# A change to a kernel

A Trainium2 kernel in Tile. Each change is traced through the code before it is run; then its result is given, and at the end why.

## The inputs

From the reference program:

~~~python
D_MODEL = 1024
BATCH = 1
SEQ = 1024
DEPTH = 1
D_MIX = D_MODEL
M_HEADS = 4
M_DH = 96
M_W = M_HEADS * M_DH
M_CHUNK = 64
M_CONV = 4
A_HEADS = 6
A_KV = 2
A_DH = 64
A_W = A_HEADS * A_DH
A_KVW = A_KV * A_DH
WINDOW = 128
S_HEADS = 4
S_DH = 64
S_W = S_HEADS * S_DH
S_BLOCK = 128
EPS = 1e-6
SPLITS = (M_W, M_W, M_HEADS, M_HEADS, M_W,
          A_W, A_KVW, A_KVW, A_W,
          S_W, S_W, S_W, S_W)
N_IN = int(sum(SPLITS))
OFFSETS = tuple(int(o) for o in np.cumsum(SPLITS)[:-1])
N_META = 16
D_CONV = D_MODEL
CONV_WIDTH = 31
N_HEADS = 8
HEAD_DIM = 128
N_KV_HEADS = 2
N_IDX_HEADS = 8
IDX_DIM = 64
TOPK_MAX = 256
D_FF = 2816
FFN_CONV_WIDTH = 3
ROPE_THETA = 10000.0
Q_BLOCK = 128
META_BONUS = 1e30
COLS = (
    2 * D_CONV,
    N_HEADS * HEAD_DIM,
    N_KV_HEADS * HEAD_DIM,
    N_KV_HEADS * HEAD_DIM,
    N_IDX_HEADS * IDX_DIM,
    IDX_DIM,
    N_IDX_HEADS,
    2 * D_MODEL,
)
D_IN_PROJ = sum(COLS)
_drawn_inputs = setup_inputs
def setup_inputs(seed=0):
    out = dict(first_inputs(seed))
    for name, value in second_inputs(seed + 1).items():
        if name != "x":
            out[name + "_2"] = value
    return out
def setup_inputs(seed=0):
    import zlib
    import numpy as np
    out = dict(_drawn_inputs(seed))
    spreads = {}
    factors = {'g_post': 2.927,
     'm_conv_b': 6.033,
     'm_b_i': 64.0,
     'm_norm_g': 4.487,
     'm_skip': 6.975,
     'a_sinks': 41.068,
     'conv_ln_g_2': 2.883,
     'conv_ln_b_2': 23.974,
     'conv_dw_b_2': 8.0,
     'ffn_dw_b_2': 8.0}
    for name, (base, spread) in spreads.items():
        noise = np.random.default_rng([zlib.crc32(name.encode()), seed]).standard_normal(out[name].shape)
        drawn = base * np.exp(spread * noise) if base else spread * noise
        out[name] = __import__('jax').numpy.asarray(drawn.astype(out[name].dtype))
    for name, factor in factors.items():
        out[name] = (out[name] * factor).astype(out[name].dtype)
    return out
~~~

## The kernel

This version passes the check below. Parts that the changes do not touch are left out, as marked.

~~~python
from contextlib import ExitStack
import numpy as np
import concourse.bacc as _bacc
import concourse.bass as bass
import concourse.tile as tile
from concourse import mybir
from concourse._compat import with_exitstack
from concourse.bass_utils import run_bass_kernel_spmd
F32 = mybir.dt.float32
F32R = mybir.dt.float32r
BF16 = mybir.dt.bfloat16
U16 = mybir.dt.uint16
I32 = mybir.dt.int32
AF = mybir.ActivationFunctionType
OP = mybir.AluOpType
AX = mybir.AxisListType
PSUM = bass.MemoryType.PSUM
DRAM = bass.MemoryType.DRAM
P = 128
D = 1024
T = 1024
NM = 16
L = T + NM
EPS = 1e-6
BIG = 1e30
DFF = 2816
HT = 512
NU = 45
NT2 = 7
NHF = 6
NLT = 3
NSB = 11
NCV = 4
NDQ = 4
UW = 544
HW = (528, 512)
CH = ((0, 0, 264), (0, 264, 528), (1, 0, 256), (1, 256, 512))
WCOLS = 1056
A_PERM = [0, 3, 1, 4, 2, 5]
VEC = (
    ("c", 8), ("b_mod", 24), ("g_pre", 8), ("g_post", 8), ("m_conv_w", 12), ("m_conv_b", 3),
    ("m_norm_g", 3), ("m_skip", 3), ("m_b_i", 1), ("m_b_f", 1), ("a_sinks", 6),
    ("mix_norm_g", 8), ("conv_ln_g", 8), ("conv_ln_b", 8), ("conv_dw_w", 248), ("conv_dw_b", 8),
    ("ffn_norm_g", 8), ("ffn_dw_w", 132), ("ffn_dw_b", 44), ("final_norm_g", 8),
)
VOFF = {}
_o = 0
for _n, _w in VEC:
    VOFF[_n] = (_o, _w)
    _o += _w
NVEC = _o
def lay_features(v):
    return np.ascontiguousarray(v.reshape(-1, P).T)
def lay_taps(w):
    t, c = w.shape
    return np.ascontiguousarray(w.reshape(t, c // P, P).transpose(2, 1, 0).reshape(P, -1))
def lay_weight(w):
    k, n = w.shape
    return np.ascontiguousarray(w.reshape(k // P, P, n // P, P).transpose(2, 1, 0, 3))
def lay_moving(w, per):
    k, n = w.shape
    return np.ascontiguousarray(w.reshape(k // (P * per), per, P, n).transpose(0, 2, 1, 3))
def shape_constants():
    i = np.arange(P)
    r = i[:, None]
    c = i[None, :]
    ident = (r == c).astype(np.float32)
    ones = np.ones((P, P), np.float32)
    strict = np.where(c < r, 0.0, -BIG).astype(np.float32)
    tri_t = np.where(r <= c, 0.0, BIG).astype(np.float32)
    causal = np.where(c <= r, 0.0, -BIG).astype(np.float32)
    cap = np.where(c <= r, 3.4e38, -3.0e38).astype(np.float32)
    s = np.arange(2 * P)[None, :]
    rel = P + r - s
    band = (rel >= 0) & (rel < P)
    slopes = 2.0 ** (-8.0 * np.arange(1, 7) / 6)
    swa = [np.where(band, -(np.float32(slopes[h]) * rel.astype(np.float32)), -BIG) for h in range(6)]
    first = np.zeros((P, P), np.float32)
    first[:, 0:NM] = np.where(i[None, 0:NM] <= i[:, None] % NM, 0.0, -BIG)
    return np.ascontiguousarray(np.concatenate([ident, ones, strict, tri_t, causal, cap, first], 1)), \
        np.ascontiguousarray(np.stack(swa, 1).astype(np.float32))
def rope_tables():
    pos = np.arange(L, dtype=np.float32)
    out = []
    for half in (64, 32):
        inv = (10000.0 ** (-np.arange(half) / half)).astype(np.float32)
        ang = (pos[:, None] * inv[None, :]).astype(np.float32)
        cos, sin = np.cos(ang).T, np.sin(ang).T
        reps = P // (2 * half)
        out.append(np.concatenate([cos, cos] * reps, 0))
        out.append(np.concatenate([-sin, sin] * reps, 0))
    return np.ascontiguousarray(np.stack(out, 1).astype(np.float32))
class Kernel:
    def __init__(self, ctx, tc, io, out, dbg=None):
        self.ctx, self.tc, self.nc, self.io, self.out, self.dbg = ctx, tc, tc.nc, io, out, dbg
    def pool(self, name, bufs, space=None):
        kw = {} if space is None else {"space": space}
        return self.ctx.enter_context(self.tc.tile_pool(name=name, bufs=bufs, **kw))
    def setup(self):
        nc = self.nc
        self.cp = self.pool("cp", 1)
        self.wp = self.pool("wp", 1)
        self.up = self.pool("up", NU)
        self.pp = self.pool("pp", 1, PSUM)
        self.t2, self.stat = self.t2_main, self.tp
        self.dp = self.pool("dp", 1, DRAM)
        self.vec = self.cp.tile([P, NVEC], F32, name="vec")
        nc.sync.dma_start(self.vec, self.io["vec"])
        d = lambda n, shape: self.dp.tile(shape, F32, name=n)
        self.sgd, self.yd = d("sgd", [2, 8, P, HT]), d("yd", [2, 8, P, HT])
        self.sd = [d(f"sd{f}", [8, P, HW[f]]) for f in range(2)]
        self.qid, self.kd, self.qd = d("qid", [4, P, L]), d("kd", [2, P, L]), d("qd", [8, P, L])
        self.mkd = self.dp.tile([8, P, L], BF16, name="mkd")
        self.ud, self.mbd = (d(n, [8, P, L]) for n in ("ud", "mbd"))
        self.gd, self.cvd, self.od = d("gd", [16, P, L]), d("cvd", [8, P, L]), d("od", [8, P, L])
        self.h2, self.s2, self.h3 = {}, {}, {}
        self.bits = self.cp.tile([P, 33], I32, name="bits")
        nc.sync.dma_start(self.bits, self.io["bits"])
        self.cst = self.cp.tile([P, 7, P], F32, name="cst")
        nc.sync.dma_start(self.cst, self.io["cst"].rearrange("p (a b) -> p a b", b=P))
        self.ident, self.ones, self.strict, self.tri_t, self.causal, self.cap = (self.cst[:, i] for i in range(6))
    def v(self, name, j=0, n=1):
        o, w = VOFF[name]
        return self.vec[:, o + j:o + j + n]
    def unit(self, shape, dt=F32, name="u"):
        return self.up.tile(list(shape), dt, name=name, tag="unit", bufs=NU)
    def cv(self, n, name, dt=F32):
        return self.up.tile([P, UW], dt, name=name, tag="cv", bufs=NCV)[:, :n]
    def dq(self, n, name, dt=F32):
        w = UW if dt not in (BF16, U16) else 2 * UW
        return self.up.tile([P, w], dt, name=name, tag="dq", bufs=NDQ)[:, :n]
    def hf(self, n, name, dt=F32):
        return self.up.tile([P, 264], dt, name=name, tag="hf", bufs=NHF)[:, :n]
    def sb(self, n, name, dt=F32):
        return self.up.tile([P, UW], dt, name=name, tag="sb", bufs=NSB)[:, :n]
    def mm(self, n):
        t = self.pp.tile([P, 512], F32, name="mm", tag="mm", bufs=2)
        return t[:, :n]
    def sc(self, n=512):
        t = self.pp.tile([P, 512], F32, name="sc", tag="sc", bufs=2)
        return t[:, :n]
    def tp(self, n=512):
        t = self.pp.tile([P, 512], F32, name="tp", tag="tp", bufs=2)
        return t[:, :n]
    def ot(self, n=512):
        t = self.pp.tile([P, 512], F32, name="ot", tag="ot", bufs=2)
        return t[:, :n]
    def split(self, hi, lo, x, eng=None):
        self.nc.scalar.activation(hi, x, AF.Copy)
        (eng or self.nc.vector).tensor_sub(lo, x, hi.bitcast(F32))
    def load_w(self, dram, a, b, eng=None):
        raw, hi, lo = (
            self.wp.tile([P, WCOLS], dt, name=n, tag=n, bufs=bufs)[:, :a * b].rearrange("p (a b) -> p a b", b=b)
            for n, dt, bufs in (("wraw", F32, 2), ("whi", F32R, 3), ("wlo", F32R, 3)))
        self.nc.sync.dma_start(raw, dram)
        self.split(hi, lo, raw, eng or self.nc.gpsimd)
        return hi, lo
    def gemm(self, ps, w, xs, lo, hi):
        wh, wl = w
        n, last = 0, 3 * len(xs) - 1
        for k, (xh, xl) in enumerate(xs):
            for a, b in ((wh, xh), (wh, xl), (wl, xh)):
                self.nc.tensor.matmul(ps, a[:, k], b[:, lo:hi], start=n == 0, stop=n == last)
                n += 1
    def rsqrt(self, y, ms, t):
        nc = self.nc
        nc.scalar.activation(y, ms, AF.Ln)
        nc.scalar.activation(y, y, AF.Exp, scale=-0.5)
        nc.vector.tensor_tensor(t, y, y, op=OP.mult)
        nc.vector.scalar_tensor_tensor(t, t, -0.5, ms, op0=OP.mult, op1=OP.mult)
        nc.vector.scalar_tensor_tensor(y, t, 1.5, y, op0=OP.add, op1=OP.mult)
    def sigmoid(self, out, x):
        nc = self.nc
        nc.scalar.activation(out, x, AF.Exp, scale=-1.0)
        nc.scalar.activation(out, out, AF.Ln, bias=1.0)
        nc.scalar.activation(out, out, AF.Exp, scale=-1.0)
    def lt(self, n=512, name="lt", p=P):
        return self.up.tile([P, UW], F32, name=name, tag="lt", bufs=NLT)[:p, :n]
    def t2_main(self, n=512, name="t2", p=P):
        return self.up.tile([P, UW], F32, name=name, tag="t2", bufs=NT2)[:p, :n]
    def rstd(self, acc, count):
        nc = self.nc
        n = acc.shape[-1]
        y, t, ms = self.t2(n, "rs_y"), self.t2(n, "rs_t"), self.t2(n, "rs_ms")
        for o in range(0, n, 512):
            e = min(n, o + 512)
            ps = self.stat(e - o)
            nc.tensor.matmul(ps, self.ones, acc[:, o:e], start=True, stop=True)
            nc.vector.tensor_scalar(ms[:, o:e], ps, 1.0 / count, EPS, op0=OP.mult, op1=OP.add)
        self.rsqrt(y, ms, t)
        return y
    def sumsq(self, tiles):
        nc = self.nc
        acc = None
        for t in tiles:
            n = t.shape[-1]
            if acc is None:
                acc = self.t2(n, "ss_acc")
                nc.scalar.activation(acc, t, AF.Square)
            else:
                sq = self.t2(n, "ss_sq")
                nc.scalar.activation(sq, t, AF.Square)
                nc.vector.tensor_tensor(acc, acc, sq, op=OP.add)
        return acc
    def stream(self, src, n, name):
        for k in range(8):
            t = self.t2(n, name)
            self.nc.sync.dma_start(t, src(k))
            yield t
    def mod_part(self, g):
        nc = self.nc
        ps = self.tp(8)
        for j in range(8):
            for i in range(2):
                w = self.unit([P, 4, P], name="wmod")
                nc.sync.dma_start(w, self.io["w_mod"][8 * g + j][:, 4 * i:4 * i + 4])
                for k in range(4):
                    nc.tensor.matmul(ps[:, j:j + 1], w[:, k], self.ca[:, 4 * i + k:4 * i + k + 1],
                                     start=i + k == 0, stop=i + k == 4)
        nc.vector.tensor_tensor(self.mod[:, 8 * g:8 * g + 8], ps, self.v("b_mod", 8 * g, 8), op=OP.add)
    def x_in(self, f):
        return lambda k: self.io["xT"][k][:, HT * f:HT * f + HT]
    def norm_in(self, f):
        nc = self.nc
        if f == 0:
# ... lines 226 to 233 left out
            self.ga = self.cp.tile([P, 8], F32, name="ga")
# ... lines 235 to 251 left out
    def start(self):
        nc = self.nc
        nc.scalar.preload_act_table_set("natural_log_exp_and_others")
        self.ca = self.cp.tile([P, 8], F32, name="ca")
        self.sigmoid(self.ca, self.v("c", 0, 8))
        nc.vector.tensor_tensor(self.ca, self.ca, self.v("c", 0, 8), op=OP.mult)
        self.mod = self.cp.tile([P, 24], F32, name="mod")
        self.h = {}
        self.norm_in(0)
    def proj(self, f, j):
        w = self.load_w(self.io["w_in1"][j], 8, P)
        ps = self.mm(HT)
        self.gemm(ps, w, self.h[f], 0, HT)
        return ps
    def v_group(self, f, g, n, evac):
        nc = self.nc
        w = [self.load_w(self.io[f"w_v{g}"][i], 4, n) for i in range(2)]
        for b in range(4):
            ps = self.mm(n)
            m = 0
            s = slice(P * b, P * b + P)
# ... lines 273 to 278 left out
    def mlstm_in(self, f):
# ... lines 280 to 319 left out
        g["ift"] = self.mp.tile([P, 2, 4, 4], F32, name="ift", bufs=2)
# ... lines 321 to 325 left out
        def evac1(b, ps):
            nc.scalar.activation(g["v1"][b][:, 0:2, 0:96], ps[:, 0:192].rearrange("p (h e) -> p h e", h=2), AF.Copy)
            nc.vector.tensor_copy(flat[b][:, 194:258], ps[:, 192:256])
            nc.vector.tensor_copy(g["ift"][:, :, b], ps[:, 256:264].rearrange("p (g h) -> p g h", g=2))
        def evac2(b, ps):
            nc.vector.tensor_copy(flat[b][:, 258:290], ps[:, 0:32])
            nc.vector.tensor_copy(flat[b][:, 291:387], ps[:, 32:128])
            nc.scalar.activation(self.av[f][:, b], ps[:, 128:256], AF.Copy)
        self.v_group(f, 1, 264, evac1)
        self.v_group(f, 2, 256, evac2)
    def mlstm(self, f):
# ... lines 337 to 341 left out
        li, lf, b, a, cm, mt, wi, em, ws, tmp = (t[0:16, P * i:P * i + P] for t in pairs for i in range(2))
        ps = self.tp(256)
        nc.tensor.transpose(ps[0:16, 0:P], g["ift"][:, 0].rearrange("p c h -> p (c h)"), ident)
        nc.tensor.transpose(ps[0:16, P:2 * P], g["ift"][:, 1].rearrange("p c h -> p (c h)"), ident)
# ... lines 346 to 353 left out
        nc.vector.tensor_tensor_scan(cm, a, a, -3.0e38, op0=OP.max, op1=OP.bypass)
        pr = self.tp(64)
        nc.tensor.matmul(pr[0:1, 0:16], b[:, 127:128], ident[0:16, 0:16], start=True, stop=True)
        nc.tensor.matmul(pr[0:1, 16:32], cm[:, 127:128], ident[0:16, 0:16], start=True, stop=True)
        row = mp.tile([1, 6, 16], F32, name="g_row")
        nc.vector.tensor_copy(row[:, 0:2].rearrange("p a b -> p (a b)"), pr[0:1, 0:32])
        grow, arow, mnext, mprev, mlast, carry = (row[:, i] for i in range(6))
        mfin = mp.tile([1, 4], F32, name="g_mfin", bufs=2)
        for h in range(4):
            nc.vector.tensor_tensor_scan(mnext[:, h:16:4], arow[:, h:16:4], grow[:, h:16:4],
                                         self.mfin[:, h:h + 1] if f else 0.0, op0=OP.max, op1=OP.add)
        if f:
            nc.vector.tensor_copy(mprev[:, 0:4], self.mfin)
        else:
            nc.vector.memset(mprev[:, 0:4], 0.0)
        nc.vector.tensor_copy(mprev[:, 4:16], mnext[:, 0:12])
        nc.vector.tensor_copy(mfin, mnext[:, 12:16])
        self.mfin = mfin
        nc.vector.tensor_tensor(mlast, mprev, arow, op=OP.max)
        nc.vector.tensor_sub(carry, mprev, mlast)
        nc.scalar.activation(carry, carry, AF.Exp)
        pc = self.tp(64)
        nc.tensor.matmul(pc[0:16, 0:1], mprev, ones[0:1, 0:1], start=True, stop=True)
        nc.tensor.matmul(pc[0:16, 1:2], mlast, ones[0:1, 0:1], start=True, stop=True)
        nc.tensor.matmul(pc[0:96, 32:48], ones[0:1, 0:96], carry, start=True, stop=True)
        col = mp.tile([16, 2], F32, name="g_col")
        nc.vector.tensor_copy(col[:, 0:1], pc[0:16, 0:1])
        nc.vector.tensor_scalar(col[:, 1:2], pc[0:16, 1:2], -1.0, None, op0=OP.mult)
        carb = mp.tile([96, 16], F32, name="carb")
        nc.vector.tensor_copy(carb, pc[0:96, 32:48])
        nc.vector.tensor_scalar(mt, cm, col[:, 0:1], None, op0=OP.max)
        nc.scalar.activation(wi, mt, AF.Exp, scale=-1.0, bias=col[:, 0:1])
        nc.vector.tensor_tensor(tmp, b, mt, op=OP.add)
        nc.scalar.activation(em, tmp, AF.Exp, scale=-1.0)
        nc.scalar.activation(ws, a, AF.Exp, bias=col[:, 1:2])
        pt = self.tp(64)
        for i, t in enumerate((a, wi, em, ws)):
            nc.tensor.transpose(pt[:, 16 * i:16 * i + 16], t, ident[0:16, 0:16])
        tk = mp.tile([P, 4, 16], F32, name="g_tk")
        nc.vector.tensor_copy(tk.rearrange("p a b -> p (a b)"), pt)
        a_t, wi_t, em_t, ws_t = (tk[:, i] for i in range(4))
        num = []
        for c in range(4):
            ci = 4 * f + c
            r = slice(4 * c, 4 * c + 4)
            s = slice(P * c, P * c + P)
            qp, kp = self.sc(), self.sc()
            q3, k3 = (t[0:96].rearrange("p (h t) -> p h t", h=4) for t in (qp, kp))
            tok = self.tp(384).rearrange("p (h e) -> p h e", h=4)
            for h in range(4):
                nc.tensor.matmul(q3[:, h], wqk[0][:, h], cuh[h][:, s], start=True, stop=True)
            for h in range(4):
                nc.tensor.matmul(k3[:, h], wqk[1][:, h], cuh[h][:, s], start=True, stop=True)
            for h in range(4):
                nc.tensor.matmul(tok[:, h], cuh[h][:, s], wqk[1][:, h], start=True, stop=True)
            q = self.t2(512, "m_q", 96).rearrange("p (h t) -> p h t", h=4)
            k = self.t2(512, "m_k", 96).rearrange("p (h t) -> p h t", h=4)
            kt = self.t2(384, "m_kt").rearrange("p (h t) -> p h t", h=4)
            nc.scalar.activation(q, q3, AF.Copy, scale=96 ** -0.5)
            nc.vector.tensor_copy(k, k3)
            nc.scalar.activation(kt, tok, AF.Copy)
            mb = self.sc().rearrange("p (h t) -> p h t", h=4)
            for h in range(4):
                nc.tensor.matmul(mb[:, h], ident[0:16, 4 * c + h:4 * c + h + 1].to_broadcast([16, P]), mt,
                                 start=True, stop=True)
            w = self.t2(512, "m_w").rearrange("p (h t) -> p h t", h=4)
            for h in range(4):
                nc.vector.scalar_tensor_tensor(w[:, h], mb[:, h], a_t[:, 4 * c + h:4 * c + h + 1], self.tri_t,
                                               op0=OP.subtract, op1=OP.max)
            nc.scalar.activation(w, w, AF.Exp, scale=-1.0)
            st = self.sc().rearrange("p (h t) -> p h t", h=4)
            for h in range(4):
                nc.tensor.matmul(st[:, h], k[:, h], q[:, h], start=True, stop=True)
            nc.vector.tensor_tensor(w, st, w, op=OP.mult)
            v1 = g["v1"][c]
            nm = self.unit([P, 4, 97], name="num")
            num.append(nm)
            p2 = self.ot(388).rearrange("p (h e) -> p h e", h=4)
            for h in range(4):
                nc.tensor.matmul(p2[:, h], w[:, h], v1[:, h], start=True, stop=True)
            if ci:
                p1 = self.ot(388).rearrange("p (h e) -> p h e", h=4)
                for h in range(4):
                    nc.tensor.matmul(p1[:, h], q[:, h], self.ct[:, h], start=True, stop=True)
                nc.vector.tensor_tensor(nm, p1, wi_t[:, r].unsqueeze(2).to_broadcast([P, 4, 97]), op=OP.mult)
                nc.vector.tensor_tensor(nm, nm, p2, op=OP.add)
            else:
                nc.vector.tensor_copy(nm, p2)
            if ci < 7:
                vw = self.t2(388, "m_vw").rearrange("p (h t) -> p h t", h=4)
                nc.gpsimd.tensor_tensor(vw, v1, ws_t[:, r].unsqueeze(2).to_broadcast([P, 4, 97]), op=OP.mult)
                pc2 = self.ot(388)[0:96].rearrange("p (h e) -> p h e", h=4)
                for h in range(4):
                    nc.tensor.matmul(pc2[:, h], kt[:, h], vw[:, h], start=True, stop=True)
                nct = mp.tile([96, 4, 97], F32, name="m_ct", bufs=2)
                if ci:
                    nc.vector.tensor_tensor(nct, self.ct, carb[:, r].unsqueeze(2).to_broadcast([96, 4, 97]), op=OP.mult)
                    nc.vector.tensor_tensor(nct, nct, pc2, op=OP.add)
                else:
                    nc.vector.tensor_copy(nct, pc2)
                self.ct = nct
        d, t, ss, y = (mp.tile([P, 16], F32, name=n) for n in ("mo_d", "mo_t", "mo_s", "mo_y"))
        for i, nm in enumerate(num):
            den = nm[:, :, 96]
            nc.vector.scalar_tensor_tensor(d[:, 4 * i:4 * i + 4], den, -1.0, den, op0=OP.mult, op1=OP.max)
            sq = self.t2(384, "mo_sq").rearrange("p (h e) -> p h e", h=4)
            nc.vector.tensor_tensor(sq, nm[:, :, 0:96], nm[:, :, 0:96], op=OP.mult)
            nc.vector.tensor_reduce(ss[:, 4 * i:4 * i + 4], sq, axis=AX.X, op=OP.add)
        nc.vector.tensor_tensor(d, d, em_t, op=OP.max)
        nc.vector.reciprocal(d, d)
        nc.vector.tensor_tensor(ss, ss, d, op=OP.mult)
        nc.vector.tensor_tensor(ss, ss, d, op=OP.mult)
        nc.vector.tensor_scalar(ss, ss, 1.0 / 96, EPS, op0=OP.mult, op1=OP.add)
        self.rsqrt(y, ss, t)
        nc.vector.tensor_tensor(y, y, d, op=OP.mult)
        hm = []
        for i, nm in enumerate(num):
            o = self.t2(384, "mo_h")
            nc.vector.tensor_tensor(o.rearrange("p (h e) -> p h e", h=4), nm[:, :, 0:96],
                                    y[:, 4 * i:4 * i + 4].unsqueeze(2).to_broadcast([P, 4, 96]), op=OP.mult)
            hm.append(o)
        for j in range(3):
            ps = self.tp()
            for i in range(4):
                nc.tensor.transpose(ps[:, P * i:P * i + P], hm[i][:, P * j:P * j + P], self.ident)
            yt = self.y[f][j] = self.unit([P, HT], name="ym")
            nc.vector.scalar_tensor_tensor(yt, ps, self.v("m_norm_g", j), g["cu"][j], op0=OP.mult, op1=OP.add)
    def stick_in(self, f):
        nc = self.nc
        for j in range(4):
            ps = self.proj(f, 3 + j)
            t = self.unit([P, HT], name="sqk")
            nc.scalar.activation(t, ps, AF.Copy, scale=0.125 if j < 2 else 1.0)
            (self.sq if j < 2 else self.sk)[f, j % 2] = t
        for i in range(2):
            self.sv[f, i] = self.unit([P, 2, 256], name="sv")
        self.v_group(f, 3, 256, lambda b, ps: nc.vector.tensor_copy(self.sv[f, b // 2][:, b % 2], ps))
    def stick(self, f):
        nc = self.nc
        n = 0
        for j in range(2):
            self.y[f][6 + j] = self.unit([P, HT], name="ys")
        for i in range(4 * f, 4 * f + 4):
            W = P * (i + 1)
            parts = [(p, min(W, p + 512)) for p in range(0, W, 512)]
            for h in range(4):
                rows = slice(64 * (h % 2), 64 * (h % 2) + 64)
                zz, ll, at = [], [], []
                for p0, p1 in parts:
                    z, l = (self.sb(p1 - p0, nm) for nm in ("sb_z", "sb_l"))
                    ps = self.sc(p1 - p0)
                    nc.tensor.matmul(ps, self.sq[f, h // 2][rows, P * (i - 4 * f):P * (i - 4 * f) + P],
                                     self.sk[p0 // 512, h // 2][rows, 0:p1 - p0], start=True, stop=True)
                    e = p1 - p0 - (P if p1 == W else 0)
                    if e:
                        nc.scalar.activation(z[:, 0:e], ps[:, 0:e], AF.Copy)
                    if p1 == W:
                        nc.vector.tensor_tensor(z[:, e:], ps[:, e:], self.strict, op=OP.add)
                    nc.vector.tensor_scalar(l, z, 40.0, None, op0=OP.min)
                    nc.scalar.activation(l, l, AF.Exp)
                    nc.scalar.activation(l, l, AF.Ln, bias=1.0)
                    nc.vector.tensor_tensor(l, l, z, op=OP.max)
                    zz.append(z)
                    ll.append(l)
                init = 0.0
                for z, l in list(zip(zz, ll))[::-1]:
                    nc.vector.tensor_tensor_scan(l[:, ::-1], l[:, ::-1], l[:, ::-1], init, op0=OP.add, op1=OP.bypass)
                    init = l[:, 0:1]
                    nc.vector.tensor_sub(z, z, l)
                    nc.scalar.activation(z, z, AF.Exp)
                for z, t in zip(zz, ll):
                    w = z.shape[-1]
                    ps = self.tp(w)
                    for b in range(w // P):
                        nc.tensor.transpose(ps[:, P * b:P * b + P], z[:, P * b:P * b + P], self.ident)
# ... lines 529 to 533 left out
                    at.append(t)
                po = self.ot(P)
                for b in range(i + 1):
                    nc.tensor.matmul(po[rows], self.sv[b // 4, b // 2 % 2][:, b % 2, 64 * h:64 * h + 64],
                                     at[b // 4][:, P * (b % 4):P * (b % 4) + P], start=b == 0, stop=b == i)
                nc.vector.tensor_copy(self.y[f][6 + h // 2][rows, P * (i - 4 * f):P * (i - 4 * f) + P], po[rows])
    def swa_in(self, f):
        for j in range(4):
            ps = self.proj(f, 7 + j)
            t = self.unit([P, HT], name="aqk")
            self.nc.scalar.activation(t, ps, AF.Copy, scale=0.125 if j < 3 else 1.0)
            self.aq[f, j] = t
    def swa(self, f):
# ... lines 547 to 551 left out
        for n in range(4 * f, 4 * f + 4):
            blocks = [b for b in (n - 1, n) if b >= 0]
            nb = len(blocks)
            W = P * nb
            q0 = P * (n - 4 * f)
            sm = [self.unit([P, 2, W], name="a_s") for _ in range(3)]
            mx, nm, l, es = (mp.tile([P, 6], F32, name=i, bufs=2) for i in ("a_mx", "a_nm", "a_l", "a_es"))
# ... lines 559 to 579 left out
            for h in range(6):
                t = sm[h % 3][:, h // 3]
                nc.gpsimd.tensor_scalar(t, t, l[:, h:h + 1], 1.0, op0=OP.mult, op1=OP.mult)
            po = self.ot(384)
            for kv in range(2):
                rows = slice(64 * kv, 64 * kv + 64)
                pts = []
                for o in range(nb):
                    ps = self.tp(384)
                    for j in range(3):
                        nc.tensor.transpose(ps[:, P * j:P * j + P], sm[j][:, kv, P * o:P * o + P], self.ident)
# ... lines 591 to 600 left out
    def gates(self, f):
        nc = self.nc
        for j in range(8):
            ps = self.proj(f, 11 + j)
            t, g = self.t2(HT, "sg"), self.t2(HT, "sg2")
            nc.scalar.activation(g, ps, AF.Copy)
            self.sigmoid(t, g)
            nc.gpsimd.tensor_tensor(t, t, g, op=OP.mult)
            nc.sync.dma_start(self.sgd[f, j], t)
    def gate_y(self, f):
        nc = self.nc
        for j in range(8):
            y = self.y[f][j]
            sg = self.t2(HT, "sgl")
            nc.sync.dma_start(sg, self.sgd[f, j])
            nc.gpsimd.tensor_tensor(y, y, sg, op=OP.mult)
            nc.sync.dma_start(self.yd[f, j], y)
    def block1(self):
# ... lines 619 to 621 left out
        self.halo = mp.tile([P, 3, 3], F32, name="halo")
# ... lines 623 to 629 left out
        for f in range(2):
# ... lines 631 to 638 left out
            if not f:
                self.norm_in(1)
                self.mod_part(2)
                self.gpo = self.cp.tile([P, 8], F32, name="gpo")
# ... lines 643 to 645 left out
    def w_out(self, f):
# ... lines 647 to 654 left out
        o = NM if f == 0 else 0
        st = []
        for n in range(8):
            w = self.load_w(self.io["w_out"][n], 8, P)
            ps = self.mm(HT)
            self.gemm(ps, w, yy, 0, HT)
            y = self.unit([P, HW[f]], name="st")
            nc.scalar.activation(y[:, o:], ps, AF.Copy)
            st.append(y)
        rs = self.rstd(self.sumsq([t[:, o:] for t in st]), D)
        for n in range(8):
            s = st[n]
            x = self.t2(HT, "xr")
            nc.sync.dma_start(x, self.io["xT"][n][:, HT * f:HT * f + HT])
# ... lines 669 to 673 left out
            if self.dbg:
                self.dbg(f"stream{f}", n, s)
        rs = self.rstd(self.sumsq(st), D)
        self.h2[f] = []
        for n in range(8):
            hi, lo = self.unit([P, HW[f]], F32R, name="h2h"), self.unit([P, HW[f]], F32R, name="h2l")
            nc.vector.scalar_tensor_tensor(st[n], st[n], self.v("mix_norm_g", n), rs, op0=OP.mult, op1=OP.mult)
            self.split(hi, lo, st[n], nc.gpsimd if n % 2 else nc.vector)
            self.h2[f].append((hi, lo))
    def proj2(self, j, evac):
        w = self.load_w(self.io["w_in2"][j], 8, P)
        for f, lo, hi in CH:
            ps = self.mm(hi - lo)
            self.gemm(ps, w, self.h2[f], lo, hi)
            evac(f, lo, hi, ps)
    def rope_tabs(self, kind):
        nc = self.nc
        self.rt = []
        for f in range(2):
            cs = [self.unit([P, HW[f]], name="rt") for _ in range(2)]
            for i in range(2):
                nc.sync.dma_start(cs[i], self.io["rope"][:, 2 * kind + i, HW[0] * f:HW[0] * f + HW[f]])
            self.rt.append(cs)
# ... lines 697 to 709 left out
    def proj2h(self, j, f, evac):
        w = self.load_w(self.io["w_in2"][j], 8, P)
        for _, lo, hi in [c for c in CH if c[0] == f]:
            ps = self.mm(hi - lo)
            self.gemm(ps, w, self.h2[f], lo, hi)
            evac(f, lo, hi, ps)
    def indexer(self, f):
        nc = self.nc
        if not f:
# ... lines 719 to 721 left out
            self.vm = self.mp.tile([NM, 256], F32, name="vm")
            self.wix = self.mp.tile([P, 8, 8], F32, name="wix")
        kx = self.kx[f] = (self.unit([P, HW[f]], F32R, name="kxh"), self.unit([P, HW[f]], F32R, name="kxl"))
        def evac_k(f, lo, hi, ps):
            r = self.rope(32, f, lo, hi, ps)
            self.split(kx[0][:, lo:hi], kx[1][:, lo:hi], r, nc.gpsimd)
        def evac_q(j):
            def go(f, lo, hi, ps):
                r = self.rope(32, f, lo, hi, ps)
                nc.sync.dma_start(self.qid[j, :, HW[0] * f + lo:HW[0] * f + hi], r)
            return go
# ... lines 733 to 739 left out
    def values2(self, f):
        nc = self.nc
        w = [self.load_w(self.io["w_v4"][i], 4, 264) for i in range(2)]
        for b in range(4 * f - (f == 0), 4 * f + 4):
            s = slice(0, NM) if b < 0 else slice(NM * (1 - f) + P * (b - 4 * f), NM * (1 - f) + P * (b - 4 * f) + P)
            ps = self.mm(264)[:NM if b < 0 else P]
            m = 0
            for k, (hh, hl) in enumerate(self.h2[f]):
# ... lines 748 to 796 left out
    def topk(self):
        nc, mp = self.nc, self.mp
        pre, cand, tb, xm, acc, rej = (mp.tile([P, 7], I32, name=n) for n in ("tk_p", "tk_c", "tk_t", "tk_x", "tk_a", "tk_r"))
        low, lc, above, pf, sg, of = (mp.tile([P, 7], F32, name=n) for n in ("tk_l", "tk_lc", "tk_ab", "tk_pf", "tk_sg", "tk_of"))
        cnt = mp.tile([P, 2, 7], F32, name="tk_n")
# ... lines 802 to 807 left out
        slots = []
        for i in range(6):
            u = self.unit([P, 2, 528], U16, name="tk_h") if i < 4 else \
                self.up.tile([P, 2, 528], U16, name="tk_h", tag="cv", bufs=NCV)
# ... lines 812 to 820 left out
        def count(th, kind):
            for (i, p), k in key.items():
                j = self.mp.tile([P, 528], BF16, name="tk_j", bufs=1)[:, :k.shape[-1]]
                nc.vector.tensor_scalar(j, k.bitcast(kind), th[:, i - 1:i], 0.0, op0=OP.is_ge, op1=OP.add,
                                        accum_out=cnt[:, p, i - 1:i])
            nc.vector.tensor_tensor(cnt[:, 0], cnt[:, 0], cnt[:, 1], op=OP.add)
        def bit(b):
            return bits[:, b:b + 1].to_broadcast([P, 7])
# ... lines 829 to 854 left out
        left = mp.tile([P, 7], F32, name="tk_left")
# ... lines 856 to 865 left out
        need = mp.tile([P, 7], F32, name="tk_need")
# ... lines 867 to 870 left out
        for i in range(1, 8):
# ... lines 872 to 882 left out
            for p, x in enumerate(self.score[i]):
                n = x.shape[-1]
                eq = mp.tile([P, 528], BF16, name="tk_j", bufs=1)[:, :n]
# ... lines 886 to 895 left out
    def qkv2(self):
        nc = self.nc
        def evac(dst, j):
            def go(f, lo, hi, ps):
                r = self.rope(64, f, lo, hi, ps)
                nc.sync.dma_start(dst[j, :, HW[0] * f + lo:HW[0] * f + hi], r)
            return go
        for j in range(2):
            self.proj2(5 + j, evac(self.kd, j))
        for j in range(8):
            self.proj2(7 + j, evac(self.qd, j))
    def gates2(self, f):
        nc = self.nc
        def evac(j):
            def go(f, lo, hi, ps):
                t = self.hf(hi - lo, "g2")
                self.sigmoid(t, ps)
                nc.sync.dma_start(self.gd[j, :, HW[0] * f + lo:HW[0] * f + hi], t)
            return go
        for j in range(16):
            self.proj2h(31 + j, f, evac(j))
    def conv_in(self):
        nc = self.nc
        for j in range(8):
            w = [self.load_w(self.io["w_in2"][15 + 8 * g + j], 8, P) for g in (1, 0)]
            for f, lo, hi in CH:
                pg = self.mm(hi - lo)
                self.gemm(pg, w[0], self.h2[f], lo, hi)
                sg = self.hf(hi - lo, "cv_s")
                self.sigmoid(sg, pg)
                pa = self.mm(hi - lo)
                self.gemm(pa, w[1], self.h2[f], lo, hi)
                ua = self.hf(hi - lo, "cv_u")
# ... lines 929 to 931 left out
    def conv2(self, j, f):
        nc = self.nc
        n = 512 + 2 * (1 - f)
        c0 = 498 if f else 0
        t, acc = self.cv(n + 30, "cv"), self.cv(n, "cva")
        if f:
            nc.sync.dma_start(t, self.ud[j, :, c0:c0 + n + 30])
        else:
            nc.vector.memset(t[:, 0:16], 0.0)
            nc.sync.dma_start(t[:, 16:], self.ud[j, :, 0:528])
        tap = lambda i: self.v("conv_dw_w", 31 * j + i)
        nc.vector.tensor_scalar(acc, t[:, 30:30 + n], tap(30), self.v("conv_dw_b", j), op0=OP.mult, op1=OP.add)
        for i in range(30):
            nc.vector.scalar_tensor_tensor(acc, t[:, i:i + n], tap(i), acc, op0=OP.mult, op1=OP.add)
        c1 = 528 if f else 14
        nc.sync.dma_start(self.cvd[j, :, c1:c1 + n], acc)
        if self.dbg and "dw" in self.dbg.want:
            nc.sync.dma_start(self.dbg.want["dw"][j, :, c1:c1 + n], acc)
    def keys2(self, f):
        nc = self.nc
        if not f:
            self.kk = [{}, {}]
        for g in range(2):
            t = self.t2(HW[f], "kr")
            nc.sync.dma_start(t, self.kd[g, :, HW[0] * f:HW[0] * f + HW[f]])
            hi, lo = self.unit([P, HW[f]], F32R, name="kh"), self.unit([P, HW[f]], F32R, name="kl")
            self.split(hi, lo, t, nc.gpsimd)
            self.kk[g][f] = (hi, lo)
    def dsa_first(self):
        nc, mp = self.nc, self.mp
        sc = 128 ** -0.5
        for g in range(2):
            q = mp.tile([P, 4, NM], F32, name="f_q", bufs=2)
            nc.sync.dma_start(q, self.qd[4 * g:4 * g + 4, :, 0:NM].rearrange("h p t -> p h t"))
            qh, ql = (mp.tile([P, 4 * NM], F32R, name=n, bufs=2) for n in ("f_qh", "f_ql"))
# ... lines 967 to 971 left out
            lg = mp.tile([64, NM], F32, name="f_l", bufs=2)
            st = mp.tile([64, 3], F32, name="f_s", bufs=2)
            nc.vector.tensor_tensor_reduce(lg, ps, self.cst[0:64, 6, 0:NM], scale=1.0, scalar=-3.0e38,
                                           op0=OP.add, op1=OP.max, accum_out=st[:, 0:1])
            nc.vector.tensor_scalar(st[:, 1:2], st[:, 0:1], -sc, None, op0=OP.mult)
            nc.scalar.activation(lg, lg, AF.Exp, scale=sc, bias=st[:, 1:2], accum_out=st[:, 2:3])
            nc.vector.reciprocal(st[:, 2:3], st[:, 2:3])
            nc.vector.tensor_scalar(lg, lg, st[:, 2:3], None, op0=OP.mult)
            pt = self.tp(64)[0:NM]
            nc.tensor.transpose(pt, lg, self.ident[0:64, 0:64])
            p = mp.tile([NM, 64], F32, name="f_p", bufs=2)
            nc.vector.tensor_copy(p, pt)
            po = self.ot(64)
            nc.tensor.matmul(po, self.vm[:, P * g:P * g + P], p, start=True, stop=True)
            o = mp.tile([P, 4, NM], F32, name="f_o", bufs=2)
            nc.vector.tensor_copy(o, po.rearrange("p (h t) -> p h t", h=4))
            nc.sync.dma_start(self.od[4 * g:4 * g + 4, :, 0:NM].rearrange("h p t -> p h t"), o)
    def dsa(self, i):
        nc, mp = self.nc, self.mp
        sc = 128 ** -0.5
# ... lines 992 to 996 left out
        for g in range(2):
# ... lines 998 to 1002 left out
            mx, nm, l = (mp.tile([P, 4, 2], F32, name=n, bufs=2) for n in ("d_mx", "d_nm", "d_l"))
            pr = mp.tile([P, 4, 2], F32, name="d_p", bufs=2)
# ... lines 1005 to 1029 left out
            for h in range(4):
                for t in lgs[h]:
                    nc.vector.tensor_scalar(t, t, l[:, h, 0:1], None, op0=OP.mult)
            po = self.ot()
            for b in range(-1, i + 1):
                f = 0 if b < 4 else 1
                lo = 0 if b < 0 else NM * (1 - f) + P * (b - 4 * f)
                n = NM if b < 0 else P
                ps = self.tp()
                for h in range(4):
                    nc.tensor.transpose(ps[0:n, P * h:P * h + P], lgs[h][f][:, lo:lo + n], self.ident)
# ... lines 1041 to 1051 left out
    def load_split(self, src, f, name):
        nc = self.nc
        out = []
        for k in range(8):
            t = self.t2(HW[f], name)
            nc.sync.dma_start(t, src[k, :, HW[0] * f:HW[0] * f + HW[f]])
            hi, lo = self.unit([P, HW[f]], F32R, name=name + "h"), self.unit([P, HW[f]], F32R, name=name + "l")
            self.split(hi, lo, t)
            out.append((hi, lo))
        return out
    def layer_norm(self, f):
        nc = self.nc
        o = 14 if f == 0 else 0
        n = HW[f] - o
        xs = []
        for k in range(8):
            t = self.unit([P, n], name="ln")
            nc.sync.dma_start(t, self.cvd[k, :, HW[0] * f + o:HW[0] * f + HW[f]])
            xs.append(t)
        acc = self.t2(n, "ln_s")
        nc.vector.tensor_tensor(acc, xs[0], xs[1], op=OP.add)
        for k in range(2, 8):
            nc.vector.tensor_tensor(acc, acc, xs[k], op=OP.add)
        mean = self.t2(n, "ln_m")
        for a in range(0, n, 512):
            e = min(n, a + 512)
            ps = self.stat(e - a)
            nc.tensor.matmul(ps, self.ones, acc[:, a:e], start=True, stop=True)
            nc.vector.tensor_scalar(mean[:, a:e], ps, 1.0 / D, None, op0=OP.mult)
        for k in range(8):
            nc.vector.tensor_tensor(xs[k], xs[k], mean, op=OP.subtract)
        rs = self.rstd(self.sumsq(xs), D)
        out = []
        for k in range(8):
            nc.vector.tensor_tensor(xs[k], xs[k], rs, op=OP.mult)
            nc.scalar.activation(xs[k], xs[k], AF.Identity, scale=self.v("conv_ln_g", k), bias=self.v("conv_ln_b", k))
            sg = self.t2(n, "ln_g")
            self.sigmoid(sg, xs[k])
            nc.gpsimd.tensor_tensor(xs[k], xs[k], sg, op=OP.mult)
            hi, lo = self.unit([P, HW[f]], F32R, name="lnh"), self.unit([P, HW[f]], F32R, name="lnl")
            if o:
                nc.scalar.activation(hi[:, 0:o], self.cst[:, 6, 64:64 + o], AF.Copy)
                nc.scalar.activation(lo[:, 0:o], self.cst[:, 6, 64:64 + o], AF.Copy)
            self.split(hi[:, o:], lo[:, o:], xs[k])
            out.append((hi, lo))
        return out
    def load_h(self, src, f, lo, hi, name):
        t = self.hf(hi - lo, name)
        self.nc.sync.dma_start(t, src[:, HW[0] * f + lo:HW[0] * f + hi])
        return t
    def gemm_half(self, name, xs, f, evac):
        for n in range(8):
            w = self.load_w(self.io[name][n], 8, P)
            for _, lo, hi in [c for c in CH if c[0] == f]:
                ps = self.mm(hi - lo)
                self.gemm(ps, w, xs, lo, hi)
                evac(n, lo, hi, ps)
    def merge_conv(self, f, ln):
        nc = self.nc
        def evac(n, lo, hi, ps):
            sg = self.load_h(self.gd[n], f, lo, hi, "ga")
            nc.vector.tensor_tensor(sg, ps, sg, op=OP.mult)
            nc.sync.dma_start(self.mbd[n, :, HW[0] * f + lo:HW[0] * f + hi], sg)
        self.gemm_half("pw_out", ln, f, evac)
    def merge_attn(self, f, oo):
        nc = self.nc
        self.mg = []
        def evac(n, lo, hi, ps):
            sg = self.load_h(self.gd[8 + n], f, lo, hi, "gb")
            mb = self.load_h(self.mbd[n], f, lo, hi, "mb")
            if lo == 0:
                self.mg.append(tuple(self.unit([P, HW[f]], F32R, name=i) for i in ("mgh", "mgl")))
            h, l = self.mg[n]
            nc.vector.tensor_tensor(sg, ps, sg, op=OP.mult)
            nc.vector.tensor_tensor(sg, sg, mb, op=OP.add)
            self.split(h[:, lo:hi], l[:, lo:hi], sg)
        self.gemm_half("w_o", oo, f, evac)
# ... lines 1129 to 1131 left out
        def evac(n, lo, hi, ps):
            if lo == 0:
                s = self.cv(HW[f], "s2") if n % 4 == 3 else self.unit([P, HW[f]], name="s2")
                nc.sync.dma_start(s, self.sd[f][n])
                self.s2[f].append(s)
            s = self.s2[f][n][:, lo:hi]
            nc.vector.tensor_tensor(s, s, ps, op=OP.add)
            if self.dbg and f"s2_{f}" in self.dbg.want:
                nc.sync.dma_start(self.dbg.want[f"s2_{f}"][n, :, lo:hi], s)
        self.gemm_half("w_merge", self.mg, f, evac)
    def ffn_in(self, f):
        nc = self.nc
        self.h3[f] = []
        o = 14 if f == 0 else 0
        rs = self.rstd(self.sumsq([t[:, o:] for t in self.s2[f]]), D)
        for n in range(8):
            hi, lo = self.unit([P, 514], F32R, name="h3h"), self.unit([P, 514], F32R, name="h3l")
            t = self.t2(HW[f] - o, "h3t")
            nc.vector.scalar_tensor_tensor(t, self.s2[f][n][:, o:], self.v("ffn_norm_g", n), rs, op0=OP.mult, op1=OP.mult)
            if f:
                for a, b in zip((hi, lo), self.h3[0][n]):
                    nc.scalar.activation(a[:, 0:2], b[:, 512:514].bitcast(F32), AF.Copy)
            self.split(hi[:, 2 * f:], lo[:, 2 * f:], t)
            self.h3[f].append((hi, lo))
    def ffn_group(self, ps_, fs):
        nc = self.nc
        ms, wd = [], []
        for p in ps_:
            w = [self.load_w(self.io["ffn_up"][22 * i + p], 8, P, nc.vector) for i in range(2)]
            mh = {f: (self.sb(512, "mh", F32R), self.sb(512, "ml", F32R)) for f in fs}
            for f in fs:
                for c in range(2):
                    ab = []
                    for i in range(2):
                        ps = self.mm(258)
                        self.gemm(ps, w[i], self.h3[f], 256 * c, 256 * c + 258)
                        t = self.t2(256, "fa")
                        tap = lambda k: self.v("ffn_dw_w", 3 * (22 * i + p) + k)
                        nc.scalar.activation(t, ps[:, 2:258], AF.Identity, scale=tap(2),
                                             bias=self.v("ffn_dw_b", 22 * i + p))
                        for k in (1, 0):
                            nc.vector.scalar_tensor_tensor(t, ps[:, k:k + 256], tap(k), t, op0=OP.mult, op1=OP.add)
                        ab.append(t)
                    nc.scalar.activation(ab[0], ab[0], AF.Silu)
                    nc.vector.tensor_tensor(ab[0], ab[0], ab[1], op=OP.mult)
                    s = slice(256 * c, 256 * c + 256)
                    self.split(mh[f][0][:, s], mh[f][1][:, s], ab[0])
            ms.append(mh)
            wd.append(self.load_w(self.io["ffn_down"][p], 8, P, nc.vector))
        last = 3 * len(ms) - 1
        for n in range(8):
            for f in fs:
                ps = self.tp()
                m = 0
                for (wh, wl), mh in zip(wd, ms):
                    xh, xl = mh[f]
                    for a, b in ((wh, xh), (wh, xl), (wl, xh)):
                        nc.tensor.matmul(ps, a[:, n], b, start=m == 0, stop=m == last)
                        m += 1
                s = self.s2[f][n][:, NM * (1 - f):]
                nc.vector.tensor_tensor(s, s, ps, op=OP.add)
    def final(self, f):
        nc = self.nc
        tl = [t[:, NM * (1 - f):] for t in self.s2[f]]
        rs = self.rstd(self.sumsq(tl), D)
        for n in range(8):
            nc.vector.scalar_tensor_tensor(tl[n], tl[n], self.v("final_norm_g", n), rs, op0=OP.mult, op1=OP.mult)
            nc.sync.dma_start(self.out[n][:, HT * f:HT * f + HT], tl[n])
    def block2(self):
        for f in range(2):
            self.indexer(f)
        self.rope_tabs(0)
        self.topk()
        self.qkv2()
        self.conv_in()
        self.keys2(0)
        self.dsa_first()
        for i in range(4):
            self.dsa(i)
        self.gates2(0)
        for j in range(8):
            self.conv2(j, 0)
        self.keys2(1)
        for i in range(4, 8):
            self.dsa(i)
        self.gates2(1)
        for j in range(8):
            self.conv2(j, 1)
        self.t2, self.stat = self.lt, self.mm
        self.merge_conv(0, self.layer_norm(0))
        self.merge_attn(0, self.load_split(self.od, 0, "o"))
        ln = self.layer_norm(1)
        self.merge_out(0)
        oo = self.load_split(self.od, 1, "o")
        self.merge_conv(1, ln)
        self.merge_attn(1, oo)
        self.ffn_in(0)
        self.merge_out(1)
        self.t2 = self.t2_main
        self.ffn_group((0, 1), (0,))
        self.t2 = self.lt
        self.ffn_in(1)
        self.t2 = self.t2_main
        self.ffn_group((0, 1), (1,))
        for g in range(2, 22, 2):
            self.ffn_group((g, g + 1), (0, 1))
        for f in range(2):
            self.final(f)
@with_exitstack
def body(ctx, tc, io, out, dbg=None):
    k = Kernel(ctx, tc, io, out, dbg)
    k.setup()
    with tc.tile_pool(name="mp1", bufs=1) as k.mp:
        k.block1()
        for f in range(2):
            k.w_out(f)
    with tc.tile_pool(name="mp2", bufs=1) as k.mp:
        k.block2()
def layout(a):
    g = {k: np.asarray(v) for k, v in a.items()}
    io = {}
    io["xT"] = np.ascontiguousarray(g["x"][0].T).reshape(8, P, T)
    io["metaT"] = np.ascontiguousarray(g["meta_tokens_2"].T.reshape(8, P, NM).transpose(1, 0, 2))
    pad = lambda v: np.tile(v, 32)[:, None]
    parts = {
        "c": lay_features(g["c"][0]), "b_mod": lay_features(g["b_mod"][0]), "g_pre": lay_features(g["g_pre"][0]),
        "g_post": lay_features(g["g_post"][0]), "m_conv_w": lay_taps(g["m_conv_w"][0]),
        "m_conv_b": lay_features(g["m_conv_b"][0]), "m_norm_g": lay_features(g["m_norm_g"][0]),
        "m_skip": lay_features(g["m_skip"][0]), "m_b_i": pad(g["m_b_i"][0]), "m_b_f": pad(g["m_b_f"][0]),
        "a_sinks": np.tile(g["a_sinks"][0][None], (P, 1)), "mix_norm_g": lay_features(g["mix_norm_g_2"][0]),
        "conv_ln_g": lay_features(g["conv_ln_g_2"][0]), "conv_ln_b": lay_features(g["conv_ln_b_2"][0]),
        "conv_dw_w": lay_taps(g["conv_dw_w_2"][0]), "conv_dw_b": lay_features(g["conv_dw_b_2"][0]),
        "ffn_norm_g": lay_features(g["ffn_norm_g_2"][0]), "ffn_dw_w": lay_taps(g["ffn_dw_w_2"][0]),
        "ffn_dw_b": lay_features(g["ffn_dw_b_2"][0]), "final_norm_g": lay_features(g["final_norm_g_2"]),
    }
    io["vec"] = np.ascontiguousarray(np.concatenate([parts[n] for n, _ in VEC], 1))
    io["cst"], io["swab"] = shape_constants()
    io["rope"] = rope_tables()
    io["w_mod"] = lay_weight(g["w_mod"][0])
    w = g["w_in"][0]
    o = np.cumsum([0, 384, 384, 4, 4, 384, 384, 128, 128, 384, 256, 256, 256, 256])
    mu, mv, mi, mf, mz, aq, ak, av, az, sq, sk, sv, sz = (w[:, o[i]:o[i + 1]] for i in range(13))
    perm = lambda m: np.concatenate([m[:, 64 * h:64 * h + 64] for h in A_PERM], 1)
    io["w_in1"] = lay_weight(np.concatenate([mu, sq, sk, perm(aq), ak, mz, perm(az), sz], 1))
    io["w_v1"] = lay_moving(np.concatenate([mv[:, 0:256], mi, mf], 1), 4)
    io["w_v2"] = lay_moving(np.concatenate([mv[:, 256:384], av], 1), 4)
    io["w_v3"] = lay_moving(sv, 4)
    io["m_wqk"] = np.ascontiguousarray(np.stack([g["m_wq"][0], g["m_wk"][0]], 0).transpose(2, 0, 1, 3))
    wo = g["w_out"][0]
    rows = [wo[0:384]] + [wo[384 + 64 * h:448 + 64 * h] for h in A_PERM] + [wo[768:1024]]
    io["w_out"] = lay_weight(np.concatenate(rows, 0))
    bits = [1 << b for b in range(31)] + [-(1 << 31), -1]
    io["bits"] = np.ascontiguousarray(np.tile(np.array(bits, np.int32)[None], (P, 1)))
    w = g["w_in_2"][0]
    o = np.cumsum([0, 2048, 1024, 256, 256, 512, 64, 8, 2048])
    u, q, k, v, qi, ki, wi, gt = (w[:, o[i]:o[i + 1]] for i in range(8))
    io["w_in2"] = lay_weight(np.concatenate([qi, ki, ki, k, q, u, gt], 1))
    io["w_v4"] = lay_moving(np.concatenate([v, wi], 1), 4)
    io["w_o"], io["pw_out"] = lay_weight(g["attn_w_o_2"][0]), lay_weight(g["conv_pw_out_2"][0])
    io["w_merge"], io["ffn_up"] = lay_weight(g["w_merge_out_2"][0]), lay_weight(g["ffn_up_2"][0])
    io["ffn_down"] = np.ascontiguousarray(g["ffn_down_2"][0].reshape(22, P, 8, P))
    return io
def kernel(**inputs):
    io = layout(inputs)
    nc = _bacc.Bacc("TRN2", target_bir_lowering=False, num_devices=1)
    aps = {
        n: nc.dram_tensor(f"in_{n}_dram", a.shape, mybir.dt.from_np(a.dtype), kind="ExternalInput").ap()
        for n, a in io.items()
    }
    out = nc.dram_tensor("out_0_dram", (8, P, T), F32, kind="ExternalOutput").ap()
    with tile.TileContext(nc) as tc:
        body(tc, aps, out)
    r = run_bass_kernel_spmd(nc, [{f"in_{n}_dram": a for n, a in io.items()}], core_ids=[0])
    return np.ascontiguousarray(r.results[0]["out_0_dram"].reshape(D, T).T)[None]
~~~

## The check

Each version is built for the chip and then run in the instruction-level simulator with its race detector on. The run must end, and the outputs must be finite and agree with the reference within bounds. A version can fail by a data race, a semaphore race, a deadlock, NaN or inf, wrong values, a read of memory that it has not written, or a refusal by the build. The simulator fills memory that was never written with NaN and refuses most reads of bytes that still belong to an earlier tile. Tile gives a tile its slot at its first write; tiles of one tag take their slots in the order in which the code first writes them, while other ready work may be reordered; a deadlock over slots is found when the kernel is built. The race detector takes semaphore waits and drains, with what follows from them, as order. Queue order serves between TensorE's matmuls and transposes, except in the row-tile case below; on another engine it does not order a compute instruction's write after an earlier compute instruction's read, whatever the distance. It also counts as data races, when nothing orders them, two engines on one PSUM bank and 32-partition quadrant, reads included; two matmuls from different row tiles of one tiling mode into one bank and quadrant; and two Pool instructions in which different Q7 cores both read or both write the same 16 partitions, the cores being counted from each operand's start partition. A wait on an engine's compute instruction covers its earlier compute instructions. Most reads of SBUF or PSUM bytes last written under another tensor's name are refused, padding included.

## Change 1, to the kernel above

~~~diff
--- before.py
+++ after.py
@@ -102,7 +102,7 @@
         self.wp = self.pool("wp", 1)
         self.up = self.pool("up", NU)
         self.pp = self.pool("pp", 1, PSUM)
-        self.t2, self.stat = self.t2_main, self.tp
+        self.t2, self.stat = self.t2_main, self.st
         self.dp = self.pool("dp", 1, DRAM)
         self.vec = self.cp.tile([P, NVEC], F32, name="vec")
         nc.sync.dma_start(self.vec, self.io["vec"])
@@ -142,8 +142,11 @@
     def tp(self, n=512):
         t = self.pp.tile([P, 512], F32, name="tp", tag="tp", bufs=2)
         return t[:, :n]
+    def st(self, n=512):
+        t = self.pp.tile([P, 512], F32, name="st", tag="st", bufs=1)
+        return t[:, :n]
     def ot(self, n=512):
-        t = self.pp.tile([P, 512], F32, name="ot", tag="ot", bufs=2)
+        t = self.pp.tile([P, 512], F32, name="ot", tag="ot", bufs=1)
         return t[:, :n]
     def split(self, hi, lo, x, eng=None):
         self.nc.scalar.activation(hi, x, AF.Copy)
@@ -432,7 +435,7 @@
             for h in range(4):
                 nc.tensor.matmul(p2[:, h], w[:, h], v1[:, h], start=True, stop=True)
             if ci:
-                p1 = self.ot(388).rearrange("p (h e) -> p h e", h=4)
+                p1 = self.tp(388).rearrange("p (h e) -> p h e", h=4)
                 for h in range(4):
                     nc.tensor.matmul(p1[:, h], q[:, h], self.ct[:, h], start=True, stop=True)
                 nc.vector.tensor_tensor(nm, p1, wi_t[:, r].unsqueeze(2).to_broadcast([P, 4, 97]), op=OP.mult)
@@ -442,7 +445,7 @@
             if ci < 7:
                 vw = self.t2(388, "m_vw").rearrange("p (h t) -> p h t", h=4)
                 nc.gpsimd.tensor_tensor(vw, v1, ws_t[:, r].unsqueeze(2).to_broadcast([P, 4, 97]), op=OP.mult)
-                pc2 = self.ot(388)[0:96].rearrange("p (h e) -> p h e", h=4)
+                pc2 = self.st(388)[0:96].rearrange("p (h e) -> p h e", h=4)
                 for h in range(4):
                     nc.tensor.matmul(pc2[:, h], kt[:, h], vw[:, h], start=True, stop=True)
                 nct = mp.tile([96, 4, 97], F32, name="m_ct", bufs=2)
@@ -1217,7 +1220,7 @@
         self.gates2(1)
         for j in range(8):
             self.conv2(j, 1)
-        self.t2, self.stat = self.lt, self.mm
+        self.t2, self.stat = self.lt, self.st
         self.merge_conv(0, self.layer_norm(0))
         self.merge_attn(0, self.load_split(self.od, 0, "o"))
         ln = self.layer_norm(1)
~~~

### Trace

1. The hunks in order.
 - `setup`: `self.stat` now binds `self.st` instead of `self.tp`. It selects the PSUM tile used by `rstd` and `layer_norm`.
 - New method `st`: a [P, 512] F32 PSUM tile, tag "st", one slot. `ot` keeps its shape and drops from two slots to one.
 - `mlstm`: `p1` moves from tag "ot" to tag "tp", 388 columns.
 - `mlstm`: `pc2` moves from "ot" to "st", 388 columns, partitions 0 to 95.
 - `block2`: for the tail, `self.stat` binds `self.st` instead of `self.mm`.

2. PSUM space. Each tile is 512 x 4 = 2048 bytes per partition, one bank. Before: mm 2, sc 2, tp 2, ot 2, which is 8. After: mm 2, sc 2, tp 2, st 1, ot 1, which is 8. The Trainium skill gives PSUM eight 2 KiB banks per partition, so the sum fits exactly, and no hidden tag could already have existed beside the first eight.

3. Is the name `st` free? Before the change, `w_out`, `mlstm` and `dsa_first` use `st` as a local variable only, never `self.st`. `setup` reads the bound method, which the class defines. No printed line assigns `self.st`. The lookup in `rstd`, `ps = self.stat(e - o)`, gets a callable with the same signature as `tp` and `mm`.

4. Can one "ot" slot jam in `mlstm`? First trip, f=0, c=0, ci=0: `p2 = self.ot(388)`, four matmuls, then `nc.vector.tensor_copy(nm, p2)`. No p1. Then `pc2 = self.st(388)[0:96]`, four matmuls, `nc.vector.tensor_copy(nct, pc2)`. At c=1 the next `p2` takes the ot slot once that copy has ended; the copy precedes it in the code and depends on nothing later. Middle trip, ci=3: p2 is written and stays live while `p1 = self.tp(388)` is written; `nc.vector.tensor_tensor(nm, p1, ...)` reads p1, then `nc.vector.tensor_tensor(nm, nm, p2, op=OP.add)` reads p2. Only one ot tile is live. Had p1 remained on "ot" it would have needed the slot p2 holds until after p1 is read; the move to "tp" removes exactly that cycle. Last trip, ci=7: `if ci < 7` skips pc2; p2 and p1 behave as at ci=3.

5. Does `p1` fit into "tp" with two slots? The tp order around it is pt, tok(0), tok(1), p1(1), tok(2), p1(2), and so on. `pt` is read by the copy into `tk`. `tok(c)` is read by `nc.scalar.activation(kt, tok, AF.Copy)`, which the code puts before p1(c). That copy needs a t2 slot for kt: per chunk q, k, kt, w, vw take five of seven, and each is last read in its own chunk, before the later request that would take its slot. So when p1(c) asks for a bank, tok(c) can always be released, and the vector read of p1(c) needs only wi_t and nm, both available. At the end, `ps = self.tp()` for `ym` follows all p1 reads. At most two tp tiles can be wanted with earlier readers finished.

6. One slot for "st". In `rstd` with n=528 the loop makes two tiles: o=0, 512 columns, then o=512, 16 columns. Each goes matmul, then `nc.vector.tensor_scalar(ms[:, o:e], ps, ...)`; the second matmul waits for the first read, which needs only `ms`, already requested as a t2 or lt tile. For lt, y, t and ms are the three handles of NLT=3, yet a handle gets its slot only at first write: ms is first written here, with `acc` also held, then y, then t. That is acc, ms, y, with t reusing acc after the last matmul has read it. The requests for lt are unchanged, and the stat tile depends on none later than ms. In `layer_norm`, `mean` takes n=514 as 512 plus 2, sequentially again. pc2 is released by its vector read before the following chunk's pc2. No place shown holds two st tiles.

7. The other printed users of "ot". `stick`: `po = self.ot(P)`, i+1 matmuls into `po[rows]`, then a vector copy out of `po[rows]`. At i=0, h=0 rows 0 to 63; h=1 rows 64 to 127, a new tile in the same bank, waiting for the copy. Only written rows are read. `dsa_first`: one po per g, copied to `o`, and g=1 waits for it. `swa` and `dsa` show one `po` per n or g, filled inside a loop whose transposes go to tp; their evacuating lines are left out, as are `scores` and parts of `values2`, and are not guessed at. No printed `ot` use keeps two alive.

8. Could greedy reordering still close a slot cycle? Each tag gives slots in code order. Take the earliest unfinished instruction: everything it reads is done, and every tile ahead of it in its tag has finished its accesses unless still live in the code. From steps 4 to 7 live tiles never exceed the slots, so that instruction can proceed.

9. Bank conflicts and row tiles. p1 contracts K=96 from partition 0, pc2 and p2 contract 128, and rstd contracts 128; all start at row 0, so no different row tiles of one mode meet in st, or through p1 in tp. Reuse of a bank passes through a vector or scalar read, and the first new matmul waits for the release of the old tile, covering PE write against engine read. p1 and p2 lie in different banks, so writing one while reading the other is allowed.

10. Legality and accumulation bits. The Trainium skill allows VectorE at most one PSUM tensor input: `nm, p1, wi_t` has p1 only; `nm, nm, p2` has p2 only; `nct, nct, pc2` has pc2 only. GpSimd touches only vw, v1 and ws_t. Each head's matmul into p1 or pc2 has `start=True, stop=True`, a group of one, so the clearing of the bank's bits by the next head loses no sum; the data stays. Columns 0 to 387 are all written before the read, on partitions 0 to 127 for p1 and 0 to 95 for pc2, which is what is read.

11. The tail. `self.stat = self.st` takes the sums out of the mm rotation; `ffn_group` uses mm and tp, and `final` uses st through `rstd`. Nothing there holds st over another request for it.

12. Weighing. No fault was found. The riskiest access is p2 in the only ot bank, held across p1; it is closed by `p1 = self.tp(388)` and by the `nm, nm, p2` add that frees p2 in its own chunk. The remaining doubt is an unseen second live `ot` tile, which would be a deadlock. The forecast is that the version passes.

Verdict before the run: it passes the check (chance of passing: 91 in 100).

### Result

The version passed the check.

## Why change 1 passed

A near version deadlocked:

~~~text
DeadlockException: Deadlock detected!
Tile ot_1566 (needed by I-1567, InstMatmult from kernel.py::440) is waiting for a slot of tag 'ot' (without tag= or offset=, a tile's tag is its name) of pool 'pp' (bufs=1); all of that tag's slots are held by ot_1561.
Tile m_q_1659 (needed by I-1662, InstActivation from kernel.py::415) is waiting for a slot of tag 't2' of pool 'up' (bufs=7); all of that tag's slots are held by m_kt_1539, m_kt_1600, m_q_1537, m_q_1598, m_vw_1573, m_vw_1634, m_w_1609.
[cut]
~~~

From that version to this one:

~~~diff
--- before.py
+++ after.py
@@ -436,5 +436,5 @@
                 nc.tensor.matmul(p2[:, h], w[:, h], v1[:, h], start=True, stop=True)
             if ci:
-                p1 = self.ot(388).rearrange("p (h e) -> p h e", h=4)
+                p1 = self.tp(388).rearrange("p (h e) -> p h e", h=4)
                 for h in range(4):
                     nc.tensor.matmul(p1[:, h], q[:, h], self.ct[:, h], start=True, stop=True)
@@ -446,5 +446,5 @@
                 vw = self.t2(388, "m_vw").rearrange("p (h t) -> p h t", h=4)
                 nc.gpsimd.tensor_tensor(vw, v1, ws_t[:, r].unsqueeze(2).to_broadcast([P, 4, 97]), op=OP.mult)
-                pc2 = self.ot(388)[0:96].rearrange("p (h e) -> p h e", h=4)
+                pc2 = self.st(388)[0:96].rearrange("p (h e) -> p h e", h=4)
                 for h in range(4):
                     nc.tensor.matmul(pc2[:, h], kt[:, h], vw[:, h], start=True, stop=True)
~~~

The weakest place is one chunk of `mlstm`. `p2 = self.ot(388)` is written first, and its last read is `nc.vector.tensor_tensor(nm, nm, p2, op=OP.add)`. That add needs `nm`, which is first written by the multiply that reads `p1`. So `p1` and `p2` must be live together, while `ot` now has `bufs=1`. `p1 = self.tp(388)` gives `p1` a bank of another tag, where `tok` is released by `nc.scalar.activation(kt, tok, AF.Copy)` without needing `p1`.

The near version has `p1 = self.ot(388)`. Its message says `ot_1566`, needed by I-1567, a matmul, waits for the only slot, held by `ot_1561`; by the hunk header, line 440 is the matmul into `p1`, so `ot_1566` is `p1`, and the `ot` tile requested just before it in the code is `p2` of the same chunk. The other line that differs, `pc2`, is not named in the message. `p1` waits for `p2`'s release, and that release waits for the add, which waits for `p1`. The line on `m_q_1659` is likely a consequence: `m_q_1537` is still owed to the `p1` matmuls, so `t2` fills up.

The rule comes from the code and the message: tiles live at once must not exceed their tag's slots. The earlier kernel kept `p1` on `ot` safely because `ot` had two.

The trace in hindsight. The forecast was right. Step 4 decided it: it names the cycle that would arise "Had p1 remained on "ot"", which is what the near run shows, and step 5 closes the new place in `tp`. Recounted: banks 2+2+2+1+1 = 8; five `t2` tiles per chunk (q, k, kt, w, vw) of seven; the statistics split 512+16 and 512+2. One detail is off: step 3 gives `st` the same signature as `tp` and `mm`, but `def mm(self, n)` has no default; the printed calls of `self.stat` all pass a width, so nothing follows from it. 

Steps 7 and 8 rest partly on left-out lines: the evacuation of `po` in `swa` and `dsa`, and unseen users of `ot`. The pass settles that doubt, and the one in step 12 about an unseen second live `ot` tile, for the build and the simulator. The chip was not run.

To carry over. When a PSUM tag is cut to one slot, look for two of its tiles that are live together, above all where freeing the first needs a result read from the second, and check that one of them has moved to a tag whose earlier tiles are released without it.
